# A change to a kernel

A Trainium2 kernel in raw Bass. Each change is traced through the code before it is run; then its result is given, and at the end why.

## The inputs

From the reference program:

~~~python
D_MODEL = 1024
BATCH = 1
SEQ = 256
DEPTH = 1
DEC_BATCH = 1
DEC_SEQ = 32
PAST_LEN = 256
CHUNK = 64
Q_BLOCK = 128
ATT_WIDTH = D_MODEL // 2
HEAD_DIM = 64
N_HEADS = ATT_WIDTH // HEAD_DIM
IDX_HEADS = 8
IDX_DIM = 64
TOPK_MAX = 256
POOL_WIDTH = D_MODEL - ATT_WIDTH
POOL_WINDOWS = (2, 4, 8, 16)
POOL_GROUPS = 4
POOL_GROUP_WIDTH = POOL_WIDTH // POOL_GROUPS
POOL_PAST = 15
N_EXPERTS = 32
TOP_K = 4
D_FF = D_MODEL
SWIGLU_LIMIT = 7.0
SWIGLU_ALPHA = 1.702
LN_EPS = 1e-5
DEEPNORM_ALPHA = (2 * DEPTH) ** 0.25
DEEPNORM_BETA = (8 * DEPTH) ** -0.25
Q_OFF = 0
K_OFF = Q_OFF + N_HEADS * HEAD_DIM
V_OFF = K_OFF + HEAD_DIM
QI_OFF = V_OFF + HEAD_DIM
KI_OFF = QI_OFF + IDX_HEADS * IDX_DIM
WI_OFF = KI_OFF + IDX_DIM
U_OFF = WI_OFF + IDX_HEADS
IN_COLS = U_OFF + POOL_WIDTH
kernel_name = "hymba_dsa_pool_moe_deepnorm_stream"
_drawn_inputs = setup_inputs
def setup_inputs(seed: int = 0) -> dict:
    key = jax.random.key(seed)
    ks = jax.random.split(key, 24)
    f32 = jnp.float32
    nrm = lambda k, shape: jax.random.normal(k, shape, f32)
    w_in = nrm(ks[7], (DEPTH, D_MODEL, IN_COLS)) * D_MODEL ** -0.5
    w_in = w_in.at[:, :, V_OFF:QI_OFF].multiply(DEEPNORM_BETA)
    return {
        'x_prompt': nrm(ks[0], (BATCH, SEQ, D_MODEL)),
        'x_sample': nrm(ks[1], (DEC_BATCH, DEC_SEQ, D_MODEL)),
        'cache_k': nrm(ks[2], (DEPTH, DEC_BATCH, PAST_LEN, HEAD_DIM)),
        'cache_v': nrm(ks[3], (DEPTH, DEC_BATCH, PAST_LEN, HEAD_DIM)),
        'cache_kidx': nrm(ks[4], (DEPTH, DEC_BATCH, PAST_LEN, IDX_DIM)),
        'state_pool': nrm(ks[5], (DEPTH, DEC_BATCH, POOL_PAST, POOL_WIDTH)),
        'ln0_g': 1.0 + 0.02 * nrm(ks[6], (D_MODEL,)),
        'ln0_b': 0.02 * nrm(ks[8], (D_MODEL,)),
        'w_in': w_in,
        'w_o': nrm(ks[9], (DEPTH, D_MODEL, D_MODEL)) * (D_MODEL ** -0.5) * DEEPNORM_BETA,
        'pool_w': nrm(ks[10], (DEPTH, POOL_GROUPS, POOL_GROUP_WIDTH, POOL_GROUP_WIDTH)) * POOL_GROUP_WIDTH ** -0.5,
        'pool_scale': 1.0 + 0.02 * nrm(ks[11], (DEPTH, POOL_WIDTH)),
        'ln1_g': 1.0 + 0.02 * nrm(ks[12], (DEPTH, D_MODEL)),
        'ln1_b': 0.02 * nrm(ks[13], (DEPTH, D_MODEL)),
        'w_router': nrm(ks[14], (DEPTH, D_MODEL, N_EXPERTS)) * D_MODEL ** -0.5,
        'b_router': 0.01 * nrm(ks[15], (DEPTH, N_EXPERTS)),
        'w1': nrm(ks[16], (DEPTH, N_EXPERTS, D_MODEL, 2 * D_FF)) * D_MODEL ** -0.5,
        'b1': 0.01 * nrm(ks[17], (DEPTH, N_EXPERTS, 2 * D_FF)),
        'w2': nrm(ks[18], (DEPTH, N_EXPERTS, D_FF, D_MODEL)) * (D_FF ** -0.5) * DEEPNORM_BETA,
        'b2': 0.01 * nrm(ks[19], (DEPTH, N_EXPERTS, D_MODEL)),
        'ln2_g': 1.0 + 0.02 * nrm(ks[20], (DEPTH, D_MODEL)),
        'ln2_b': 0.02 * nrm(ks[21], (DEPTH, D_MODEL)),
    }
def setup_inputs(seed=0):
    import zlib
    import numpy as np
    out = dict(_drawn_inputs(seed))
    spreads = {}
    factors = {'pool_scale': 3.45,
     'b_router': 3.426,
     'b1': 8.0,
     'b2': 8.0,
     'ln2_g': 2.946,
     'ln2_b': 2.749}
    for name, (base, spread) in spreads.items():
        noise = np.random.default_rng([zlib.crc32(name.encode()), seed]).standard_normal(out[name].shape)
        drawn = base * np.exp(spread * noise) if base else spread * noise
        out[name] = __import__('jax').numpy.asarray(drawn.astype(out[name].dtype))
    for name, factor in factors.items():
        out[name] = (out[name] * factor).astype(out[name].dtype)
    return out
~~~

## The kernel

This version passes the check below. Parts that the changes do not touch are left out, as marked.

~~~python
from contextlib import ExitStack
import concourse.bass as bass
from concourse import mybir
F32 = mybir.dt.float32
F32R = mybir.dt.float32r
BF16 = mybir.dt.bfloat16
I32 = mybir.dt.int32
U32 = mybir.dt.uint32
ALU = mybir.AluOpType
ACT = mybir.ActivationFunctionType
AX = mybir.AxisListType.X
P = 128
CHUNK = 64
HEAD_DIM = 64
N_HEADS = 8
POOL_PAST = 15
WINDOWS = (2, 4, 8, 16)
TOP_K = 4
LIMIT = 7.0
SWIGLU_ALPHA = 1.702
LN_EPS = 1e-5
RESIDUAL = 2.0 ** 0.25
HIDDEN_KEY = -1.0e30
TAKEN = -3.0e38
BLK = 64
def encoder_kernel(nc, ins, outs):
# ... lines 27 to 30 left out
    S, D = x_prompt.shape[1:]
    TS = x_sample.shape[1]
    PAST = cache_k.shape[2]
    NE = w_router.shape[2]
    F = w2.shape[2]
    IN = w_in.shape[2]
    KT = D // P
    TOK = S + TS
    NT = 3
    TOKP = NT * P
    tiles = [(0, P, P), (P, P, 2 * P), (S, TS, PAST + TS)]
    topk = [min(256, S // 4)] * 2 + [min(256, (PAST + TS) // 4)]
    assert (S, TS, D, F, PAST, KT) == (2 * P, 32, 1024, 1024, 2 * P, 8)
    K_OFF = N_HEADS * HEAD_DIM
    QI_OFF = K_OFF + 2 * HEAD_DIM
    KI_OFF = QI_OFF + N_HEADS * HEAD_DIM
    U_OFF = KI_OFF + HEAD_DIM + N_HEADS
    KW = HEAD_DIM + N_HEADS
    LAST_BLK = -(-TOK // BLK)
    SLOT = 2 * 2 * F
    NSLOT = 6
    UW = POOL_PAST + S + POOL_PAST + TS
    U_S = POOL_PAST + S
    with ExitStack() as ctx:
        def sb(name, shape, dt=F32):
            return ctx.enter_context(nc.sbuf_tensor(name, shape, dt))
        def sem(name):
            return ctx.enter_context(nc.semaphore(name))
        ring = sb("ring", [P, NSLOT, SLOT])
        area = sb("area", [P, KT * IN])
        rows = sb("rows", [P, NT, D])
        tokT = sb("tokT", [P, KT, TOK])
        lnb = sb("lnb", [P, 2, D])
# ... lines 64 to 66 left out
        w_router_sb = sb("w_router_sb", [P, KT, NE])
        b_router_sb = sb("b_router_sb", [P, NE])
        pool_scale_sb = sb("pool_scale_sb", [P, 4])
        giveT = sb("giveT", [P, TOKP], F32R)
        y_sb = sb("y_sb", [P, D], F32R)
        ident = sb("ident", [P, P])
        iota_slot = sb("iota_slot", [P, LAST_BLK * BLK])
        iota_exp = sb("iota_exp", [P, NE])
        before = sb("before", [P, P], BF16)
        ones_b = sb("ones_b", [P, P], BF16)
        same_exp = sb("same_exp", [3 * NE, NE + 1])
        sel = sb("sel", [3 * NE, BLK], BF16)
        gcol = sb("gcol", [P, 1])
        x_gcol = sb("x_gcol", [P, 1])
        stats = sb("stats", [P, NT, 2, 6])
        moments = sb("moments", [P, NT, 2])
        veps = sb("veps", [P, NT])
        std = sb("std", [P, NT])
        rstd = sb("rstd", [P, NT])
        w_idx = sb("w_idx", [P, NT, N_HEADS])
        max8 = sb("max8", [P, NT, 8])
        row_max = sb("row_max", [P, NT, N_HEADS])
        neg_max = sb("neg_max", [P, NT, N_HEADS])
        row_sum = sb("row_sum", [P, NT, N_HEADS])
        row_inv = sb("row_inv", [P, NT, N_HEADS])
# ... lines 92 to 103 left out
        chosen_b = sb("chosen_b", [P, NT, NE], BF16)
        gate_w = sb("gate_w", [P, NT, NE + 1])
        place = sb("place", [P, NT, NE + 1])
        blocks_f = sb("blocks_f", [1, 3, NE])
        blocks_i = sb("blocks_i", [1, 2, NE], I32)
        w_o_sb = area[:, 0:KT * D].rearrange("p (k n) -> p k n", k=KT)
        out_acc = area[:, KT * D:KT * D + NT * D].rearrange("p (t n) -> p t n", t=NT)
        sums_a = area[:, KT * D:KT * D + 4 * UW].rearrange("p (g n) -> p g n", g=4)
# ... lines 112 to 145 stand in the diff
        pick = carve(area, NT * 2 * BLK).rearrange("p (t h s) -> p t h s", t=NT, h=2)
        g_sb = carve(area, F // 2)
        u_sb = carve(area, F // 2)
        sig_sb = carve(area, F // 2)
        h_sb = carve(area, F // 2)
        hT = carve(area, 4 * P).rearrange("p (c h s) -> p c h s", c=4, h=2)
        x_xT = carve(area, KT * BLK).rearrange("p (k s) -> p k s", k=KT)
        x_pick = carve(area, NT * 2 * BLK).rearrange("p (t h s) -> p t h s", t=NT, h=2)
        x_giveT = carve(area, TOKP)
        x_y = carve(area, D // 2)
        assert used[0] <= KT * D
        ps = ctx.enter_context(nc.psum_tensor("ps", [P, 8, 512], F32))
        ps_gu = ps[:, 0:2, :]
        ps_x = ps[:, 2, :].rearrange("p (k s) -> p k s", k=KT)
        ps_hT = ps[:, 3, :]
        ps_y = ps[:, 4, :]
        ps_c = ps[:, 5:7, :]
        ps_g = ps[:, 7, 0:TOKP + 1]
        x_ps_g = ps[:, 3, 0:TOKP + 1]
        zero_rows = sem("zero_rows")
        ident0 = sem("ident0")
        before0 = sem("before0")
        same0 = sem("same0")
        ident_ready = sem("ident_ready")
        const_ready = sem("const_ready")
        pool_step = sem("pool_step")
        x_in = [sem(f"x_in{t}") for t in range(2)]
        ln_in = [sem(f"ln_in{i}") for i in range(3)]
        w_in_in = [sem(f"w_in_in{i}") for i in range(3)]
        cache_in = sem("cache_in")
        small_in = sem("small_in")
        state_in = sem("state_in")
        w_o_in = sem("w_o_in")
        w_in_slot = [sem(f"w_slot{s}") for s in range(NSLOT)]
        bias_in = sem("bias_in")
        bias_left = sem("bias_left")
        bias_ready = sem("bias_ready")
        rows_out = sem("rows_out")
        final_out = sem("final_out")
        dve_step = sem("dve_step")
        var_ready = sem("var_ready")
        std_ready = sem("std_ready")
        ln_done = sem("ln_done")
        tokT_ps = sem("tokT_ps")
        tokT_sb = sem("tokT_sb")
        proj_ps = sem("proj_ps")
# ... lines 192 to 196 left out
        idx_ps = sem("idx_ps")
        idx_relu = sem("idx_relu")
        idx_used = sem("idx_used")
# ... lines 200 to 202 left out
        stateT_ps = sem("stateT_ps")
        stateT_sb = sem("stateT_sb")
        poolmm_ps = sem("poolmm_ps")
# ... lines 206 to 261 left out
        def broadcast_row(ap):
            return ap.rearrange("(a n) -> a n", a=1).partition_broadcast(P) if len(ap.shape) == 1 \
                else ap.partition_broadcast(P)
        w1_v = w1[0].rearrange("e (p k) n -> e p (k n)", k=KT)
        w2_v = w2[0].rearrange("e (h p c) n -> e h p (c n)", h=2, c=4)
        w1_t = ring[:, 0:4, :].rearrange("p s (k n) -> p (s k) n", k=2)
        w2_t = ring[:, 4:6, :].rearrange("p s (c n) -> p s c n", c=4)
        x_views = [x_prompt[0].rearrange("(t p) d -> p t d", p=P), x_sample[0]]
        order = [(KI_OFF, KW)] + [(QI_OFF + P * i, P) for i in range(4)] + [(K_OFF, P)] \
            + [(P * i, P) for i in range(4)] + [(U_OFF + P * i, P) for i in range(4)]
        chunk_of = [0] * 5 + [1] * 5 + [2] * 4
        chunks = [(QI_OFF, U_OFF), (0, QI_OFF), (U_OFF, IN)]
        w_in_sb, at = [], 0
        for a, b in chunks:
            w_in_sb.append(area[:, at:at + KT * (b - a)].rearrange("p (j n) -> p j n", j=KT))
            at += KT * (b - a)
        assert KT * (U_OFF - 0) >= KT * D
        def proj_bank(i):
            return 4 + (i % 4 if i < 10 else i % 2)
        def qk_bank(h):
            return ps[:, h % 3, :]
        block = ctx.enter_context(nc.Block())
        @block.sync
        def _(sp):
            sp.dma_start(rows[:, 0:2, :], x_views[0]).then_inc(x_in[0], 16)
            sp.wait_ge(zero_rows, 1)
            sp.dma_start(rows[0:TS, 2, :], x_views[1]).then_inc(x_in[1], 16)
            sp.dma_start(lnb[:, 0, :], ln0_g.partition_broadcast(P)).then_inc(ln_in[0], 16)
            sp.dma_start(lnb[:, 1, :], ln0_b.partition_broadcast(P)).then_inc(ln_in[0], 16)
            w_in_v = w_in[0].rearrange("(p j) n -> p j n", j=KT)
            for i, (a, b) in enumerate(chunks):
                if i == 1:
                    for part in range(3):
                        r = slice(part * NE, (part + 1) * NE)
                        sp.dma_start(bias_f[r, 0:2 * F], b1[0]).then_inc(bias_in, 16)
                        sp.dma_start(bias_f[r, 2 * F:3 * F], b2[0]).then_inc(bias_in, 16)
                sp.dma_start(w_in_sb[i], w_in_v[:, :, a:b]).then_inc(w_in_in[i], 16)
                if i == 0:
                    sp.dma_start(cache_rows[:, :, 0:HEAD_DIM],
                                 cache_k[0, 0].rearrange("(c p) d -> p c d", p=P)).then_inc(cache_in, 16)
                    sp.dma_start(cache_rows[:, :, HEAD_DIM:P],
                                 cache_kidx[0, 0].rearrange("(c p) d -> p c d", p=P)).then_inc(cache_in, 16)
                    sp.dma_start(cache_vr[:, :, :],
                                 cache_v[0, 0].rearrange("(c p) d -> p c d", p=P)).then_inc(cache_in, 16)
                    sp.dma_start(state_rows[:, :], state_pool[0, 0]).then_inc(state_in, 16)
            sp.dma_start(pool_w_sb[:, :, :], pool_w[0].rearrange("g c d -> c g d")).then_inc(small_in, 16)
            sp.dma_start(pool_scale_sb[:, :], pool_scale[0].rearrange("(g p) -> p g", p=P),
                         allow_slow_non_contiguous=True).then_inc(small_in, 16)
            sp.dma_start(w_router_sb[:, :, :], w_router[0].rearrange("(p j) n -> p j n", j=KT)).then_inc(small_in, 16)
            sp.dma_start(b_router_sb[:, :], b_router[0].partition_broadcast(P)).then_inc(small_in, 16)
            for s in range(2):
                sp.dma_start(ring[:, s, :], w1_v[0, :, s * SLOT:(s + 1) * SLOT]).then_inc(w_in_slot[s], 16)
# ... lines 314 to 321 stand in the diff
                    sp.dma_start(dram[0, 0, t * P:(t + 1) * P, :],
# ... lines 323 to 338 stand in the diff
            sp.dma_start(lnb[:, 0, :], ln2_g[0].partition_broadcast(P)).then_inc(ln_in[2], 16)
            sp.dma_start(lnb[:, 1, :], ln2_b[0].partition_broadcast(P)).then_inc(ln_in[2], 16)
            with sp.Fori(1, NE) as e:
                for s in range(4):
                    sp.wait_ge(slot_free[s], e)
                    sp.dma_start(ring[:, s, :], w1_v[bass.ds(e, 1), :, s * SLOT:(s + 1) * SLOT]
                                 .rearrange("e p n -> p (e n)")).then_inc(w_in_slot[s], 16)
                for h in range(2):
                    sp.wait_ge(slot_free[4 + h], e)
                    sp.dma_start(ring[:, 4 + h, :], w2_v[bass.ds(e, 1), h]
                                 .rearrange("e p n -> p (e n)")).then_inc(w_in_slot[4 + h], 16)
        @block.gpsimd
        def _(pool):
            nc.gpsimd.memset(rows[:, 2, :], 0.0).then_inc(zero_rows, 1)
            nc.gpsimd.memset(ident[:, :], 0.0).then_inc(ident0, 1)
            pool.wait_ge(ident0, 1)
            nc.gpsimd.affine_select(out=ident[:, :], in_=ident[:, :], compare_op=ALU.not_equal, fill=1.0, base=0,
# ... lines 356 to 358 left out
            nc.gpsimd.affine_select(out=before[:, :], in_=before[:, :], compare_op=ALU.is_ge, fill=1.0, base=0,
# ... lines 360 to 363 left out
            nc.gpsimd.tensor_tensor(same_exp[:, 0:NE], ident[0:3 * NE, 0:NE], ident[0:3 * NE, NE:2 * NE],
                                    ALU.add).then_inc(same0, 1)
            pool.wait_ge(same0, 1)
            nc.gpsimd.tensor_tensor(same_exp[:, 0:NE], same_exp[:, 0:NE], ident[0:3 * NE, 2 * NE:3 * NE],
                                    ALU.add).then_inc(const_ready, 1)
            nc.gpsimd.memset(logits[:, :, :], 0.0).then_inc(const_ready, 1)
            nc.gpsimd.iota(iota_slot[:, :], [[1, LAST_BLK * BLK]], base=0, channel_multiplier=0,
                           allow_small_or_imprecise_dtypes=True).then_inc(const_ready, 1)
            nc.gpsimd.iota(iota_exp[:, :], [[1, NE]], base=0, channel_multiplier=0,
                           allow_small_or_imprecise_dtypes=True).then_inc(const_ready, 1)
            nc.gpsimd.iota(rcount[:, :, :], [[0, 4], [1, 16]], base=1, channel_multiplier=0,
                           allow_small_or_imprecise_dtypes=True).then_inc(const_ready, 1)
            nc.gpsimd.memset(uext[:, :, 0:POOL_PAST], 0.0).then_inc(const_ready, 1)
            pool.wait_ge(proj_sb, len(order))
            pool.wait_ge(stateT_sb, 1)
            pool.wait_ge(proj_ps, len(order))
            src, dst, step = uext, sums_a, 0
            for level in range(4):
                back = 1 << level
                a = 2 * back - 1
                nc.gpsimd.tensor_tensor(dst[:, level:4, a:UW], src[:, level:4, a:UW],
                                        src[:, level:4, a - back:UW - back], ALU.add).then_inc(pool_step, 1)
                step += 1
# ... lines 387 to 392 stand in the diff
            mm = nc.tensor.matmul
            tr = nc.tensor.transpose
            def rows_to_tokT(done, ready):
                for t, (t0, n, _) in enumerate(tiles):
                    if t >= 1:
                        keep_warm(8)
                    pe.wait_ge(done, t + 1)
                    for j in range(KT):
                        last = tr(ps[:, t * 2 + j // 4 if t < 2 else 4, (j % 4) * P:(j % 4) * P + n] if t < 2 else
                                  ps[:, 4, j * TS:(j + 1) * TS],
                                  rows[0:n, t, j:D:KT], ident[0:n, 0:n])
                        if t < 2 and j % 4 == 3:
                            last.then_inc(ready, 1)
                    if t == 2:
                        last.then_inc(ready, 1)
            def keep_warm(n):
                for _ in range(n):
                    mm(ps[:, 7, 0:P], ident[:, :], ident[:, :], start=True, stop=True)
            pe.wait_ge(ident_ready, 1)
            keep_warm(24)
            rows_to_tokT(ln_done, tokT_ps)
            def project(i):
                c0, w = order[i]
                chunk = chunk_of[i]
                c0 -= chunks[chunk][0]
                pe.wait_ge(w_in_in[chunk], 16)
                if i == 0:
                    pe.wait_ge(tokT_sb, 5)
                if i >= 4:
                    pe.wait_ge(proj_sb, max(k for k in range(i) if proj_bank(k) == proj_bank(i)) + 1)
                for j in range(KT):
                    last = mm(ps[0:w, proj_bank(i), 0:TOK], w_in_sb[chunk][:, j, c0:c0 + w], tokT[:, j, :],
                              start=(j == 0), stop=(j == KT - 1))
                last.then_inc(proj_ps, 1)
            for i in range(6):
                project(i)
            pe.wait_ge(cache_in, 48)
            for c in range(2):
                last = tr(ps[:, 0, c * P:(c + 1) * P], cache_rows[:, c, :], ident[:, :])
            last.then_inc(cacheT_ps, 1)
            pe.wait_ge(proj_sb, 6)
            for t, (t0, n, _) in enumerate(tiles):
                bank, at = (1, t * (P + KW)) if t < 2 else (2, 0)
                tr(ps[0:n, bank, at:at + P], kvT[:, t0:t0 + n], ident[:, :])
                last = tr(ps[0:n, bank, at + P:at + P + KW], kwT[0:KW, t0:t0 + n], ident[0:KW, 0:KW])
# ... lines 438 to 441 left out
            def index_logits(t):
                t0, n, nk = tiles[t]
                k0 = 0 if t < 2 else S
                for pair in range(4):
# ... lines 446 to 452 left out
                    last.then_inc(idx_ps, 1)
# ... lines 454 to 462 left out
            def logits_of(t):
                t0, n, nk = tiles[t]
                k0 = 0 if t < 2 else S
                for h in range(N_HEADS):
                    done = N_HEADS * t + h
                    if h >= 3:
                        pe.wait_ge(qk_used, done - 2)
                    elif h == 0 and t >= 1:
                        pe.wait_ge(qk_used, done)
# ... lines 472 to 505 left out
            def turn_att(t):
                t0, n, _ = tiles[t]
                pe.wait_ge(att_ready, t + 1)
                for k in range(4):
                    last = tr(ps[:, 3, k * n:(k + 1) * n], att_rows[0:n, k * P:(k + 1) * P], ident[0:n, 0:n])
                last.then_inc(attT_ps, 1)
            def mix(t, ks, start, stop):
                t0, n, _ = tiles[t]
                for k in ks:
                    for half in range(2):
                        dst = ps[0:n, 4 * t + half, :] if t < 2 else ps[half * TS:(half + 1) * TS, 2, :]
                        last = mm(dst, tokT[:, k, t0:t0 + n], w_o_sb[:, k, half * 512:(half + 1) * 512],
# ... lines 518 to 520 left out
            logits_of(0)
            project(10)
            project(11)
            attend(0)
            logits_of(1)
            project(12)
            project(13)
            pe.wait_ge(state_in, 16)
# ... lines 529 to 535 stand in the diff
            logits_of(2)
            turn_att(1)
            pe.wait_ge(proj_sb, len(order))
            pe.wait_ge(stateT_sb, 1)
            for part, at in ((0, U_S - POOL_PAST), (1, UW - POOL_PAST)):
                for g in range(4):
                    last = tr(ps[0:POOL_PAST, 4 + part, g * P:(g + 1) * P], uext[:, g, at:at + POOL_PAST],
                              ident[:, :])
            last.then_inc(lastu_ps, 1)
            att_ks, pool_ks = (0, 1, 2, 3), (4, 5, 6, 7)
            pe.wait_ge(w_o_in, 16)
# ... lines 547 to 552 left out
            for g in range(4):
                if g >= 2:
                    pe.wait_ge(poolT_sb, g - 1)
                mm(ps[:, 4 + g % 2, 0:TOK], pool_w_sb[:, g, :], diffT[:, g, :],
                   start=True, stop=True).then_inc(poolmm_ps, 1)
# ... lines 558 to 563 left out
            def rows_to_ps(t, banks):
                _, n, _ = tiles[t]
                pe.wait_ge(ln_done, NT + t + 1)
                for j in range(KT):
                    dst = ps[:, banks[j // 4], (j % 4) * P:(j % 4) * P + n] if t < 2 \
# ... lines 569 to 574 left out
            def route(t, copies):
                t0, n, _ = tiles[t]
# ... lines 577 to 602 left out
            def gather(one, ready, want, done):
                pe.wait_ge(ready, want)
# ... lines 605 to 608 left out
                last.then_inc(done, 1)
            def up_products(x, e, free):
# ... lines 611 to 615 left out
                for k in range(KT):
                    if k % 2 == 0:
                        pe.wait_ge(w_in_slot[k // 2], 16 * (e + 1))
# ... lines 619 to 630 left out
            def down_products(e, h, free):
# ... lines 632 to 636 left out
                pe.wait_ge(w_in_slot[4 + h], 16 * (e + 1))
# ... lines 638 to 645 left out
            def turn_pick(src, dst, gates_of, done):
# ... lines 647 to 651 left out
                last.then_inc(done, 1)
            def combine(t, done, dst=ps_c):
# ... lines 654 to 656 left out
                last.then_inc(done, 1)
            def x_combine(t, done):
# ... lines 659 to 661 left out
                last.then_inc(done, 1)
# ... lines 663 to 665 left out
            pe.wait_ge(bias_ready, 1)
            pe.wait_ge(blocks_ready, 1)
            with pe.Fori(0, NE) as e:
                more = pe.value_load(blocks_i[0:1, 0, bass.ds(e, 1)], min_val=0, max_val=LAST_BLK - 1)
                with pe.If(more > 0):
                    base = pe.value_load(blocks_i[0:1, 1, bass.ds(e, 1)], min_val=0, max_val=NE * LAST_BLK)
# ... lines 672 to 710 left out
            for t in range(NT):
                combine(t, comb_done[t], dst=(ps_c, ps[:, 0:2, :], ps[:, 2:4, :])[t])
        @block.scalar
        def _(act):
            copy = nc.scalar.copy
            def sqrt_of(base, ts=range(NT)):
                for t in ts:
                    n = tiles[t][1]
                    act.wait_ge(var_ready, base + t + 1)
                    nc.scalar.activation(std[0:n, t:t + 1], veps[0:n, t:t + 1], ACT.Sqrt).then_inc(std_ready, 1)
            def tokT_copies(src, done, banks, parts=range(5)):
                for i in parts:
                    act.wait_ge(src, i + 1)
                    if i < 4:
                        t, q = i // 2, i % 2
                        copy(tokT[:, 4 * q:4 * q + 4, t * P:(t + 1) * P],
                             ps[:, banks[i], :].rearrange("p (j t) -> p j t", j=4)).then_inc(done, 1)
                    else:
                        copy(tokT[:, :, S:TOK],
                             ps[:, banks[i], 0:KT * TS].rearrange("p (j t) -> p j t", j=KT)).then_inc(done, 1)
            sqrt_of(0)
            tokT_copies(tokT_ps, tokT_sb, range(5))
            def take(i):
                c0, w = order[i]
                bank = ps[:, proj_bank(i), :]
                act.wait_ge(proj_ps, i + 1)
                if i in (0, 5):
                    lo, raw = (kiT2, kwT) if i == 0 else (kT2, kvT)
                    for half in range(2):
                        r = slice(half * HEAD_DIM, (half + 1) * HEAD_DIM)
                        copy(lo[r, 0:S], bank[0:HEAD_DIM, 0:S])
                        copy(lo[r, S + PAST:S + PAST + TS], bank[0:HEAD_DIM, S:TOK])
                    copy(raw[0:w, :], bank[0:w, 0:TOK]).then_inc(proj_sb, 1)
                elif i < 5:
                    copy(qiT[:, i - 1, :], bank[:, 0:TOK]).then_inc(proj_sb, 1)
                elif i < 10:
                    copy(qT[:, i - 6, :], bank[:, 0:TOK]).then_inc(proj_sb, 1)
                else:
                    g = i - 10
                    copy(uext[:, g, POOL_PAST:U_S], bank[:, 0:S])
                    copy(uext[:, g, U_S + POOL_PAST:UW], bank[:, S:TOK]).then_inc(proj_sb, 1)
# ... lines 752 to 754 left out
            for half in range(2):
                r = slice(half * HEAD_DIM, (half + 1) * HEAD_DIM)
                copy(kT2[r, S:S + PAST], ps[0:HEAD_DIM, 0, 0:PAST])
                last = copy(kiT2[r, S:S + PAST], ps[HEAD_DIM:P, 0, 0:PAST])
# ... lines 759 to 762 left out
            copy(kv_rows[0:TS, 2, :], ps[0:TS, 2, 0:P + KW]).then_inc(kvrow_sb, 1)
            def relu_of(t):
                _, n, nk = tiles[t]
                for pair in range(4):
                    n_pair = 4 * t + pair
                    act.wait_ge(idx_ps, n_pair + 1)
                    if n_pair >= 2:
                        act.wait_ge(idx_used, n_pair - 1)
# ... lines 771 to 781 left out
            def exp_of(t):
                _, n, nk = tiles[t]
# ... lines 784 to 789 left out
            def probsT_copies(t):
                _, n, nk = tiles[t]
# ... lines 792 to 801 left out
            def attT_copy(t):
                t0, n, _ = tiles[t]
# ... lines 804 to 813 left out
            act.wait_ge(stateT_ps, 1)
            copy(uext[:, :, U_S:U_S + POOL_PAST],
                 ps[:, 4, 0:4 * POOL_PAST].rearrange("p (g n) -> p g n", g=4)).then_inc(stateT_sb, 1)
# ... lines 817 to 821 left out
            copy(last_u[:, :, :], ps[0:POOL_PAST, 4:6, :]).then_inc(lastu_sb, 1)
# ... lines 823 to 833 left out
            def gated_high(done):
                for g in range(2):
                    r = slice(g * BLK, (g + 1) * BLK)
                    nc.scalar.activation(y_sb[0:BLK, g * 512:(g + 1) * 512], ps_y[r, :], ACT.Copy,
                                         scale=gcol[r, :]).then_inc(done, 1)
# ... lines 839 to 841 left out
            with act.Fori(0, NE) as e:
                more = act.value_load(blocks_i[0:1, 0, bass.ds(e, 1)], min_val=0, max_val=LAST_BLK - 1)
                with act.If(more > 0):
                    base = act.value_load(blocks_i[0:1, 1, bass.ds(e, 1)], min_val=0, max_val=NE * LAST_BLK)
                    with act.Fori(0, more) as i:
# ... lines 847 to 853 left out
                        nc.scalar.activation(sig_sb, g_sb, ACT.Sigmoid, scale=SWIGLU_ALPHA).then_inc(x_sig_ready, 1)
# ... lines 855 to 858 left out
                        nc.scalar.activation(x_y, ps_y, ACT.Copy, scale=x_gcol[:, :]).then_inc(x_y_ready, 1)
                act.wait_ge(gate_ready, e + 1)
                nc.scalar.activation(sig_sb, g_sb, ACT.Sigmoid, scale=SWIGLU_ALPHA).then_inc(sig_ready, 1)
# ... lines 862 to 872 left out
            sqrt_of(2 * NT)
            for t in range(2):
                act.wait_ge(ln_done, 2 * NT + t + 1)
                act.dma_start(y_prompt[0, t * P:(t + 1) * P, :], out_acc[:, t, :]).then_inc(final_out, 16)
            act.wait_ge(ln_done, 3 * NT)
            act.dma_start(y_sample[0], out_acc[0:TS, 2, :]).then_inc(final_out, 16)
            act.wait_ge(final_out, 48)
        @block.vector
        def _(dve):
            v = nc.vector
            step = [0]
            def link(ins):
                step[0] += 1
                ins.then_inc(dve_step, 1)
                dve.wait_ge(dve_step, step[0])
            def layer_norm(t, n, src, base):
                for q in range(2):
                    ins = v.bn_stats(stats[0:n, t, q, :], src[:, q * 512:(q + 1) * 512])
                link(ins)
                link(v.bn_aggr(moments[0:n, t, :], stats[0:n, t, :, :]))
                v.tensor_scalar(veps[0:n, t:t + 1], moments[0:n, t, 1:2], LN_EPS, None, ALU.add).then_inc(var_ready, 1)
                link(v.scalar_tensor_tensor(src, src, moments[0:n, t, 0:1], lnb[0:n, 0, :], ALU.subtract, ALU.mult))
                dve.wait_ge(std_ready, base + t + 1)
                link(v.reciprocal(rstd[0:n, t:t + 1], std[0:n, t:t + 1]))
                v.scalar_tensor_tensor(src, src, rstd[0:n, t:t + 1], lnb[0:n, 1, :], ALU.mult, ALU.add)\
                    .then_inc(ln_done, 1)
            dve.wait_ge(ln_in[0], 32)
            for t, (_, n, _) in enumerate(tiles):
                dve.wait_ge(x_in[t // 2], 16)
                layer_norm(t, n, rows[0:n, t, :], 0)
            dve.wait_ge(const_ready, 8)
            for g, w in enumerate(WINDOWS):
                ins = v.tensor_scalar(rcount[:, g, :], rcount[:, g, :], float(w), None, ALU.min)
            link(ins)
            link(v.reciprocal(rcount[:, :, :], rcount[:, :, :]))
            dve.wait_ge(bias_in, 6 * 16)
            for part in (1, 2):
                r = slice(0, (3 - part) * NE)
                link(v.tensor_copy(bias_round[r, :], bias_f[r, :]))
                ins = v.tensor_tensor(bias_f[r, :], bias_f[r, :], bias_round[r, :], ALU.subtract)
                if part == 1:
                    link(ins)
            ins.then_inc(bias_left, 1)
            dve.wait_ge(kvrow_sb, 2)
            for t, (_, n, _) in enumerate(tiles):
                ins = v.tensor_scalar(w_idx[0:n, t, :], kv_rows[0:n, t, P + HEAD_DIM:P + KW],
                                      N_HEADS ** -0.5 * HEAD_DIM ** -0.5, None, ALU.mult)
            link(ins)
            def index_scores(t):
                _, n, nk = tiles[t]
                sc = score[0:n, t, 0:nk]
                for pair in range(4):
                    n_pair = 4 * t + pair
                    dve.wait_ge(idx_relu, n_pair + 1)
                    for half in range(2):
                        r, w = relu_sb[0:n, n_pair % 2, half, 0:nk], w_idx[0:n, t, 2 * pair + half:2 * pair + half + 1]
                        if pair == 0 and half == 0:
                            link(v.tensor_scalar(sc, r, w, None, ALU.mult))
                        elif half == 0:
                            link(v.scalar_tensor_tensor(sc, r, w, sc, ALU.mult, ALU.add))
                        else:
                            v.scalar_tensor_tensor(sc, r, w, sc, ALU.mult, ALU.add).then_inc(idx_used, 1)
                            dve.wait_ge(idx_used, n_pair + 1)
                if t < 2:
                    link(v.memset(score[0:CHUNK, t, nk - CHUNK:nk], HIDDEN_KEY))
            def keep_top(t):
                _, n, nk = tiles[t]
                sc = score[0:n, t, 0:nk]
                assert topk[t] % 8 == 0
                for _ in range(topk[t] // 8):
                    link(v.max(max8[0:n, t, :], sc))
                    link(v.match_replace(sc, max8[0:n, t, :], sc, TAKEN))
                link(v.tensor_scalar(sc, sc, TAKEN / 2, HIDDEN_KEY, ALU.is_gt, ALU.mult))
            def mask_logits(t):
                _, n, nk = tiles[t]
# ... lines 948 to 956 left out
                v.tensor_scalar(neg_max[0:n, t, :], row_max[0:n, t, :], -1.0, None, ALU.mult).then_inc(max_ready, 1)
            def normalise(t):
                _, n, _ = tiles[t]
# ... lines 960 to 964 left out
                v.tensor_tensor(att_rows[0:n, :].rearrange("p (h d) -> p h d", h=N_HEADS),
                                ps[0:n, 3, :].rearrange("p (h d) -> p h d", h=N_HEADS),
                                row_inv[0:n, t, :].unsqueeze(2).broadcast_to([n, N_HEADS, HEAD_DIM]),
                                ALU.mult).then_inc(att_ready, 1)
# ... lines 969 to 981 left out
            for g, w in enumerate(WINDOWS):
# ... lines 983 to 989 left out
                ins = v.scalar_tensor_tensor(diffT[:, g, S:TOK], s[:, g, U_S + POOL_PAST:UW], 1.0 / w,
                                             uext[:, g, U_S + POOL_PAST:UW], ALU.mult, ALU.subtract)
            ins.then_inc(pool_diff, 1)
            for g in range(4):
                dve.wait_ge(poolmm_ps, g + 1)
                v.tensor_scalar(tokT[:, 4 + g, :], ps[:, 4 + g % 2, 0:TOK], pool_scale_sb[:, g:g + 1], None,
                                ALU.mult).then_inc(poolT_sb, 1)
            def ln1(t):
                _, n, _ = tiles[t]
# ... lines 999 to 1003 left out
                else:
                    for half in range(2):
                        r = rows[0:TS, 2, half * 512:(half + 1) * 512]
                        ins = v.scalar_tensor_tensor(r, r, RESIDUAL, ps[half * TS:(half + 1) * TS, 2, :],
# ... lines 1008 to 1010 left out
            dve.wait_ge(ln_in[1], 32)
# ... lines 1012 to 1016 left out
            for t, (_, n, _) in enumerate(tiles):
                ins = v.tensor_tensor(logits[0:n, t, :], ps[0:n, 0, t * NE:(t + 1) * NE], b_router_sb[0:n, :], ALU.add)
            link(ins)
            for t in range(NT):
                ins = v.max(top8[:, t, :], logits[:, t, :])
# ... lines 1022 to 1024 left out
            for t in range(NT):
                ins = v.max_index(top_i[:, t, :], top8[:, t, :], logits[:, t, :])
            link(ins)
            link(v.tensor_copy(top_f[:, :, :], top_i[:, :, 0:TOP_K]))
            for t in range(NT):
                ins = v.tensor_tensor(onehot[:, t], iota_exp[:, :].unsqueeze(1).broadcast_to([P, TOP_K, NE]),
                                      top_f[:, t, :].unsqueeze(2).broadcast_to([P, TOP_K, NE]), ALU.is_equal)
            link(ins)
            for t in range(NT):
                ins = v.tensor_reduce(chosen[:, t, :], onehot[:, t].rearrange("p k e -> p e k"), AX, ALU.add)
# ... lines 1035 to 1043 left out
            for t in range(NT):
                ins = v.tensor_tensor(weighed[:, t], onehot[:, t],
                                      top_w[:, t, :].unsqueeze(2).broadcast_to([P, TOP_K, NE]), ALU.mult)
            link(ins)
            for t in range(NT):
                ins = v.tensor_reduce(gate_w[:, t, 0:NE], weighed[:, t].rearrange("p k e -> p e k"), AX, ALU.add)
# ... lines 1050 to 1071 left out
            for t, (_, n, _) in enumerate(tiles):
                v.tensor_scalar(out_acc[0:n, t, :], rows[0:n, t, :], RESIDUAL, None, ALU.mult).then_inc(acc_init, 1)
            dve.wait_ge(acc_init, NT)
            v.tensor_scalar(giveT[:, :], rows[:, 0, 0:TOKP], 0.0, None, ALU.mult).then_inc(giveT_ready, 1)
            v.tensor_scalar(y_sb[:, :], rows[:, 0, :], 0.0, None, ALU.mult).then_inc(y_ready, 1)
            def select(e):
                v.tensor_copy(sel[:, :], same_exp[:, e].broadcast_to([3 * NE, BLK])).then_inc(sel_ready, 1)
            def gated_low(e):
                for g in range(2):
                    r = slice(g * BLK, (g + 1) * BLK)
                    dve.wait_ge(y_high, 2 * e + 1 + g)
                    ins = v.scalar_tensor_tensor(y_sb[BLK:P, g * 512:(g + 1) * 512], ps_y[r, :], gcol[r, :],
                                                 y_sb[0:BLK, g * 512:(g + 1) * 512].bitcast(F32),
                                                 ALU.mult, ALU.subtract)
                ins.then_inc(y_ready, 1)
            select(slice(0, 1))
            def swiglu(gu, gate, sig, up, prod, want, h_out):
# ... lines 1089 to 1093 left out
                v.scalar_tensor_tensor(u_sb, u_sb, 1.0, g_sb, ALU.add, ALU.mult).then_inc(prod, 1)
                dve.wait_ge(prod, want)
                dve.wait_ge(sig, want)
                v.tensor_tensor(h_sb, u_sb, sig_sb, ALU.mult).then_inc(h_out, 1)
            def accumulate(t, comb, want, done, src=ps_c):
                _, n, _ = tiles[t]
                dve.wait_ge(comb, want)
                acc = out_acc[0:n, t, :].rearrange("p (h n) -> p h n", h=2)
                v.tensor_tensor(acc, acc, src[0:n, :, :], ALU.add).then_inc(done, 1)
            dve.wait_ge(blocks_ready, 1)
            with dve.Fori(0, NE) as e:
                more = dve.value_load(blocks_i[0:1, 0, bass.ds(e, 1)], min_val=0, max_val=LAST_BLK - 1)
                with dve.If(more > 0):
                    base = dve.value_load(blocks_i[0:1, 1, bass.ds(e, 1)], min_val=0, max_val=NE * LAST_BLK)
# ... lines 1108 to 1125 left out
            dve.wait_ge(ln_in[2], 32)
# ... lines 1127 to 1133 left out
def kernel(**inputs):
# ... lines 1135 to 1139 left out
    arrays, ins, outs = {}, [], []
    for name in _INS:
        a = _np.ascontiguousarray(inputs[name])
        arrays[f"in_{name}_dram"] = a
        ins.append(nc.dram_tensor(f"in_{name}_dram", a.shape, _mybir.dt.from_np(a.dtype), kind="ExternalInput").ap())
    for i, shape in enumerate(_OUTS):
        outs.append(nc.dram_tensor(f"out_{i}_dram", shape, _mybir.dt.float32, kind="ExternalOutput").ap())
# ... lines 1147 to 1149 left out
~~~

## The check

Each version is built for the chip and then run in the instruction-level simulator with its race detector on. The run must end, and the outputs must be finite and agree with the reference within bounds. A version can fail by a data race, a semaphore race, a deadlock, NaN or inf, wrong values, a read of memory that it has not written, or a refusal by the build. The simulator fills memory that was never written with NaN and refuses most reads of bytes that still belong to an earlier tile.

## Change 1, to the kernel above

~~~diff
--- before.py
+++ after.py
@@ -112,34 +112,35 @@
         sums_b = area[:, KT * D + 4 * UW:KT * D + 8 * UW].rearrange("p (g n) -> p g n", g=4)
         BP = KT * D + NT * D
         bias_parts = area[0:3 * NE, BP:BP + 3 * F // 2].bitcast(BF16)
-        assert BP + 3 * F // 2 <= KT * IN
-        spare = ring[:, 2:6, :].rearrange("p s n -> p (s n)")
+        last_u = area[0:POOL_PAST, BP + 3 * F // 2:BP + 3 * F // 2 + D].rearrange("p (s c) -> p s c", s=2)
+        assert BP + 3 * F // 2 + D <= KT * IN
         used = [0]
         def carve(base, n):
             at = used[0]
             used[0] += n
             return base[:, at:at + n]
-        qT = carve(spare, 4 * TOK).rearrange("p (i t) -> p i t", i=4)
+        spare = ring[:, 2:6, :].rearrange("p s n -> p (s n)")
         qiT = carve(spare, 4 * TOK).rearrange("p (i t) -> p i t", i=4)
-        kT2 = carve(spare, S + PAST + TS)
         kiT2 = carve(spare, S + PAST + TS)
         kvT = carve(spare, TOK)
         kwT = carve(spare, TOK)
         relu_sb = carve(spare, 4 * 288).rearrange("p (b h n) -> p b h n", b=2, h=2)
+        cache_rows = carve(spare, 2 * P).rearrange("p (c d) -> p c d", c=2)
+        assert used[0] <= SLOT
+        used[0] = SLOT
+        bias_f = carve(spare, 3 * F)[0:3 * NE, :]
+        state_rows = carve(spare, 4 * P)[0:POOL_PAST, :]
+        pool_w_sb = carve(spare, 4 * P).rearrange("p (g c) -> p g c", g=4)
+        assert used[0] == 2 * SLOT
+        qT = carve(spare, 4 * TOK).rearrange("p (i t) -> p i t", i=4)
+        kT2 = carve(spare, S + PAST + TS)
         probsT = carve(spare, 2 * 8 * P)
+        bias_round = probsT.bitcast(BF16)[0:2 * NE, 0:3 * F]
         att_rows = carve(spare, N_HEADS * HEAD_DIM)
-        cache_rows = carve(spare, 2 * P).rearrange("p (c d) -> p c d", c=2)
         cache_vr = carve(spare, 2 * HEAD_DIM).rearrange("p (c d) -> p c d", c=2)
         diffT = carve(spare, 4 * TOK).rearrange("p (g t) -> p g t", g=4)
-        pool_w_sb = carve(spare, 4 * P).rearrange("p (g c) -> p g c", g=4)
-        narrow = carve(spare, D)
-        last_u = narrow[32:32 + POOL_PAST, :].rearrange("p (s c) -> p s c", s=2)
-        state_rows = narrow[64:64 + POOL_PAST, 0:4 * P]
-        ident_state = slice(64, 64 + POOL_PAST)
         rcount = carve(spare, 4 * 16).rearrange("p (g n) -> p g n", g=4)
-        bias_round = probsT.bitcast(BF16)[0:2 * NE, 0:3 * F]
         probs = carve(spare, 8 * 288)
-        bias_f = carve(spare, 3 * F)[0:3 * NE, :]
         assert used[0] <= 4 * SLOT
         used[0] = 0
         xT = carve(area, KT * BLK).rearrange("p (k s) -> p k s", k=KT)
@@ -314,8 +315,6 @@
             sp.wait_ge(ln_done, NT)
             sp.dma_start(lnb[:, 0, :], ln1_g[0].partition_broadcast(P)).then_inc(ln_in[1], 16)
             sp.dma_start(lnb[:, 1, :], ln1_b[0].partition_broadcast(P)).then_inc(ln_in[1], 16)
-            sp.wait_ge(proj_ps, 10)
-            sp.dma_start(w_o_sb, w_o[0].rearrange("(k p) n -> p k n", p=P)).then_inc(w_o_in, 16)
             sp.wait_ge(kvrow_sb, 2)
             for t in range(2):
                 for off, dram in ((0, k_prompt), (HEAD_DIM, v_prompt), (P, kidx_prompt)):
@@ -323,16 +322,20 @@
                                  kv_rows[:, t, off:off + HEAD_DIM]).then_inc(rows_out, 16)
             for off, dram in ((0, k_sample), (HEAD_DIM, v_sample), (P, kidx_sample)):
                 sp.dma_start(dram[0, 0], kv_rows[0:TS, 2, off:off + HEAD_DIM]).then_inc(rows_out, 16)
+            sp.wait_ge(proj_ps, 10)
+            sp.dma_start(w_o_sb, w_o[0].rearrange("(k p) n -> p k n", p=P)).then_inc(w_o_in, 16)
+            sp.wait_ge(idx_ps, 4 * NT)
+            sp.wait_ge(idx_used, 4 * NT)
+            sp.dma_start(ring[:, 2, :], w1_v[0, :, 2 * SLOT:3 * SLOT]).then_inc(w_in_slot[2], 16)
             sp.wait_ge(lastu_sb, 1)
             sp.dma_start(pool_prompt[0, 0], last_u[:, 0, :]).then_inc(rows_out, 16)
             sp.dma_start(pool_sample[0, 0], last_u[:, 1, :]).then_inc(rows_out, 16)
+            sp.wait_ge(bias_ready, 1)
+            sp.wait_ge(stateT_ps, 1)
+            sp.wait_ge(poolmm_ps, 4)
+            sp.dma_start(ring[:, 3, :], w1_v[0, :, 3 * SLOT:4 * SLOT]).then_inc(w_in_slot[3], 16)
             sp.wait_ge(attT_ps, NT)
             sp.wait_ge(att_ready, NT)
-            sp.wait_ge(poolmm_ps, 4)
-            sp.wait_ge(rows_out, 16 * 11)
-            sp.wait_ge(bias_ready, 1)
-            for s in range(2, 4):
-                sp.dma_start(ring[:, s, :], w1_v[0, :, s * SLOT:(s + 1) * SLOT]).then_inc(w_in_slot[s], 16)
             for h in range(2):
                 sp.dma_start(ring[:, 4 + h, :], w2_v[0, h]).then_inc(w_in_slot[4 + h], 16)
             sp.wait_ge(ln_done, 2 * NT)
@@ -387,6 +390,7 @@
                 pool.wait_ge(pool_step, step)
                 src, dst = dst, (sums_b if dst is sums_a else sums_a)
             pool.wait_ge(bias_left, 1)
+            pool.wait_ge(proj_ps, len(order))
             nc.gpsimd.tensor_copy(bias_parts, bias_f).then_inc(bias_ready, 1)
         @block.tensor
         def _(pe):
@@ -529,7 +533,7 @@
             pe.wait_ge(proj_sb, 13)
             for g in range(4):
                 last = tr(ps[:, 4, g * POOL_PAST:(g + 1) * POOL_PAST], state_rows[:, g * P:(g + 1) * P],
-                          ident[ident_state, ident_state])
+                          ident[0:POOL_PAST, 0:POOL_PAST])
             last.then_inc(stateT_ps, 1)
             turn_att(0)
             attend(1)
~~~

### Trace

1. Hunks in order.
   - Layout: `last_u` moves to `area`, partitions 0 to 14. `spare` is re-carved: ring slot 2 takes qiT, kiT2, kvT, kwT, relu_sb and cache_rows. Slot 3 takes bias_f, state_rows and pool_w_sb. Slots 4 and 5 take the rest. `narrow` and `ident_state` go.
   - SP: the `w_o` load moves behind the kv row stores.
   - SP: the ring[2] load gets waits `idx_ps` 12 and `idx_used` 12. The ring[3] load gets `bias_ready`, `stateT_ps` and `poolmm_ps`. The wait `rows_out` 176 goes.
   - Pool: a second `proj_ps` wait appears before the `bias_parts` copy.
   - PE: the state transpose uses `ident[0:POOL_PAST, 0:POOL_PAST]`.

2. Sizes. IN = 512+128+512+72+512 = 1736, so `area` has 13888 columns. BP = 8192+3072 = 11264. `bias_parts` covers 11264 to 12800 and `last_u` covers 12800 to 13824. The assert gives 13824 <= 13888, true.
   With TOK = 288, slot 2 sums 1152+544+288+288+1152+256 = 3680 <= 4096. Slot 3 runs 4096+3072+512+512 = 8192, which is exactly 2*SLOT, so the equality assert holds.
   Then qT ends at 9344, kT2 at 9888, probsT at 11936, att_rows at 12448, cache_vr at 12576, diffT at 13728, rcount at 13792 and probs at 16096 <= 16384. `bias_round` takes 3072 of probsT's 4096 bf16 columns, and probsT is bound before it is used. Every assert holds.

3. Does `last_u` collide with something live in `area`? w_in chunks occupy 0 to 4672, 4672 to 9792 and 9792 to 13888, so `last_u` lies on chunk 2. It is written by the ACT `copy(last_u...)` from the bank 4 and 5 transposes. Those transposes are signalled by `lastu_ps`, and PE issues them after `pe.wait_ge(proj_sb, len(order))`, which is 14. All reads of chunk 2 are therefore finished. Later users are `w_o_sb` (0 to 8192), `out_acc` (8192 to 11264), `bias_parts` (to 12800), the sums (to 10736) and the expert carvings (asserted <= 8192). None reaches 12800.

4. The removed `rows_out` 176 guarded `last_u` inside the ring against w2 loads. With `last_u` outside the ring, that overwrite is impossible. The two stores still follow `sp.wait_ge(lastu_sb, 1)`. The other rows_out stores read `kv_rows`, which is not carved from `spare` in any printed line; its own declaration is left out. No printed reader of these outputs needs the removed wait.

5. Ring[2] load: is every tenant dead?
   - qiT and kiT2 are read by the index matmuls. Pairs run 0..11 with one `last.then_inc(idx_ps, 1)` each, so `idx_ps` >= 12 means the final pair has completed. The Trainium skill, on TensorE, says MATMULs start and complete in program order.
   - relu_sb: ACT writes it before `idx_relu`. DVE reads it and increments `idx_used` on the second half of each pair. First trip: pair 0, half 0 is linked, then half 1 gives value 1. Middle trip: pair 5 gives 6. Last trip: pair 11 gives 12. The first half of every pair is drained by `link` before the increment. The wait of 12 covers both buffers.
   - kvT and kwT are read by the kv transposes, whose results ACT copies out with `kvrow_sb`. SP holds `kvrow_sb` 2. The first of those increments lies in left-out lines, but DVE reads all three tiles after the same value.
   - cache_rows is read by transposes that precede the index products on PE, so `idx_ps` 12 covers them. The DMA that filled it was waited by `cache_in` 48.
   ACT's writes to these buffers precede the PE reads through `proj_sb` and the cache copies.

6. Ring[3] load. bias_f: six DMAs land before DVE's `bias_in` 96. DVE's last write gives `bias_left`, Pool reads and gives `bias_ready` 1, and SP waits for it. state_rows: its transposes end in `stateT_ps` 1, waited. pool_w_sb: four matmuls each increment `poolmm_ps`, and 4 is waited. These three are all the slot's tenants.

7. Ring[4] and ring[5] load. `attT_ps` 3 comes after `turn_att(2)`, so the logits (qT, kT2), the attention products (probsT, cache_vr) and the att_rows reads should precede it; the placement of `attend(2)` is in left-out lines. `att_ready` 3 covers the DVE writes. diffT is covered by `poolmm_ps` 4. rcount is consumed by DVE in the diff work before `pool_diff`, hence before those matmuls. probs is written by ACT and turned by PE before the probsT copies, hence before attention output. bias_round is read by DVE before `bias_left`. The waits for attT, att, poolmm and bias remain in SP program order.

8. New aliasing before reload: probsT still shares only with bias_round. DVE finishes bias_round before it reaches `index_scores` and the `max_ready` increments that drive exp and then the probsT copies. The shared pair is ordered. state_rows, bias_f and cache_rows arrive by early DMAs at columns that no earlier tenant writes, and ring slots 0 and 1 are untouched.

9. Could SP's order deadlock? `w_o` is issued before the `idx_*` waits. It needs `kvrow_sb` 2 and `proj_ps` 10, neither of which needs a later SP load: cache, state, pool_w, bias and ln1 loads are all issued earlier. PE's `w_o_in` wait follows `lastu_ps`, so `lastu_sb` does not wait on anything behind it. `poolmm_ps` 4 needs no SP load later than `w_o_in`, and it also needs `pool_diff`. Pool's `bias_ready` needs `proj_ps` 14, `stateT_sb` and `bias_left`. PE reaches `w_in_slot[2]` only in the expert part. No cycle appears. Pool's extra `proj_ps` wait is already satisfied by the one before its sums.

10. `w_o_sb` covers 0 to 8192, over chunks 0 and 1. Projections 0..9 are their only readers, and `proj_ps` 10 still precedes the load.

11. PE operands: state_rows now starts at partition 0 with 15 rows, and `ident[0:15, 0:15]` matches both start and size. Output is `ps[:, 4, ...]`, unchanged. The ACT copy reads PSUM partitions 0 to 14 and writes 0 to 14. DVE and Pool operands on bias_f still start at 0.

12. Semaphore counts: `w_in_slot[2]` and `w_in_slot[3]` each receive 16 once before the loop, matching `16 * (e + 1)` at e = 0. The loop at e = 1 waits `slot_free[s]` >= 1 before refilling. No two fills of a slot are in flight together.

13. Weighing: no fault was found. The riskiest new access is the early w1 write over relu_sb, qiT and kiT2 in ring[2]; `sp.wait_ge(idx_ps, 4 * NT)` with `sp.wait_ge(idx_used, 4 * NT)` closes it. The residual doubt is a reader hidden in left-out lines. The forecast is a pass.

Verdict before the run: it passes the check (chance of passing: 90 in 100).

### Result

The version failed with a semaphore race.

~~~text
SemaphoreRace: The program ends on core 0 but no engine of the core is ordered after these semaphore increments. Wait for each on core 0 before the program ends (a plain Pool drain also waits for Pool's own DMAs):
  semaphore $128 rows_out: SP (I-95) (incremented it to 160), SP (I-96) (incremented it to 176)
~~~

## Trying a fix

The message says that the program can end with no engine ordered after the increments of `rows_out` to 160 and 176. SP issues nine kv row stores, 6 + 3, which bring the count to 144; the stores of `pool_prompt` and `pool_sample` bring it to 160 and 176. The change deleted `sp.wait_ge(rows_out, 16 * 11)`, the only printed wait for that semaphore. Moving `last_u` to `area` removed the overwrite hazard, but not the need to see both stores complete. The first nine are not named. A repair has to wait for 176 somewhere before the end. ACT's tail, which already waits for `final_out` 48, serves without putting the stores back in front of the ring loads.

~~~diff
--- before.py
+++ after.py
@@ -881,4 +881,5 @@
             act.wait_ge(ln_done, 3 * NT)
             act.dma_start(y_sample[0], out_acc[0:TS, 2, :]).then_inc(final_out, 16)
+            act.wait_ge(rows_out, 16 * 11)
             act.wait_ge(final_out, 48)
         @block.vector
~~~

Eleven stores of 16 give exactly 176, so the new wait counts every increment and orders ACT after both named ones. All are issued by SP without needing anything from ACT's tail, so no cycle arises. No printed line writes `last_u` after the stores. The remaining risk is wrong values, which this end-of-program report does not exclude. A pass is likely. Chance of passing: 88 in 100.

The patched version passed the check.

The run confirms that ACT's wait for `rows_out` 176, beside `final_out` 48, removes the report; it does not show what covers the first nine stores, and the patched version was not run on a chip. The patch cures the fault and gives up neither an overlap nor a part of the change. "Putting the stores back in front of the ring loads" is wrong: both stores still precede the loads of ring slots 3 to 5, and only the wait stays out. SP's end would serve too.

## Why change 1 failed

The rule comes from the message: some engine of the core must be ordered after every DMA's increment before the program ends. Before the change SP itself was ordered after both stores, because it could not go on to the loads of ring slots 2 to 5 until all eleven had posted their full count.

Whether a chip would be harmed is unclear. The Trainium skill's DMA page makes the full count the only evidence that data has landed, but late landing is improbable here, since 31 rounds of expert loads follow (not run).

The trace in hindsight. Step 4 went wrong. It said "No printed reader of these outputs needs the removed wait", and so treated the wait as having one purpose, protecting `last_u` from the w2 loads. That half is correct, and step 3 supports it. The second purpose was never tested: whether anything else would wait for the last two stores before the end of the program.

The code showed it. The removed constant `16 * 11` equals the total number of stores, so it was a wait for all of them. ACT's tail closes the other outputs with a wait of the same kind, and after the change no printed line did so for `rows_out`.

Step 12 counted the weight semaphores but not this one, and step 13's "no fault was found" inherits the gap.

To carry over. When a change to a raw kernel removes a wait on a semaphore, check both what reuse or read it guarded and whether some engine of the core is still ordered after every DMA's increment of that semaphore before the program ends. For output stores, a wait for the full total on any engine is enough.
